# A change to a kernel

A Trainium2 kernel in Tile. Each change is traced through the code before it is run; then its result is given, and at the end why.

## The inputs

From the reference program:

~~~python
D_MODEL = 1024
BATCH = 1
SEQ = 1024
DEPTH = 2
D_MIX = 2 * D_MODEL
W_POOL = D_MIX // 4
W_FFT = D_MIX // 4
W_SSD = D_MIX // 4
W_ATTN = D_MIX - W_POOL - W_FFT - W_SSD
POOL_WINDOWS = (2, 4, 8, 16)
POOL_GC = W_POOL // len(POOL_WINDOWS)
SSD_HEAD_DIM = 64
SSD_HEADS = W_SSD // SSD_HEAD_DIM
SSD_GROUPS = 2
SSD_STATE = 128
CONV_K = 4
CONV_LEFT = 2
CONV_CH = W_SSD + 2 * SSD_GROUPS * SSD_STATE
CHUNK = 128
HEAD_DIM = 64
N_Q_HEADS = W_ATTN // HEAD_DIM
N_KV_HEADS = 2
Q_PER_KV = N_Q_HEADS // N_KV_HEADS
KV_W = N_KV_HEADS * HEAD_DIM
ROPE_AXIS_DIM = HEAD_DIM // 2
ROPE_THETA = 10000.0
GRID_W = 64
BLOCK_Q = CHUNK
N_META = 16
META_PAD = (-N_META) % CHUNK
NORM_EPS = 1e-6
SPLIT_SIZES = (W_POOL, W_POOL, W_FFT, W_FFT, CONV_CH, W_SSD, 2 * SSD_HEADS, W_ATTN, KV_W, KV_W, W_ATTN)
IN_COLS = sum(SPLIT_SIZES)
kernel_name = "hybrid_pool_fourier_ssd_gqa_encoder"
_drawn_inputs = setup_inputs
def setup_inputs(seed: int = 0) -> dict:
    key = jax.random.key(seed)
    ks = jax.random.split(key, 16)
    f32 = jnp.float32
    nrm = lambda k, shape, s: jax.random.normal(k, shape, f32) * s
    x = nrm(ks[0], (BATCH, SEQ, D_MODEL), 1.0)
    meta_tokens = nrm(ks[1], (N_META, D_MODEL), 1.0)
    norm_w = 1.0 + nrm(ks[2], (DEPTH, D_MODEL), 0.02)
    w_in = nrm(ks[3], (DEPTH, D_MODEL, IN_COLS), D_MODEL ** -0.5)
    w_out = nrm(ks[4], (DEPTH, D_MIX, D_MODEL), D_MIX ** -0.5)
    pool_w = nrm(ks[5], (DEPTH, len(POOL_WINDOWS), POOL_GC, POOL_GC), POOL_GC ** -0.5)
    pool_scale = 1.0 + nrm(ks[6], (DEPTH, W_POOL), 0.02)
    fourier_w = nrm(ks[7], (DEPTH, W_FFT, W_FFT), W_FFT ** -0.5)
    conv_w = nrm(ks[8], (DEPTH, CONV_K, CONV_CH), CONV_K ** -0.5)
    conv_b = nrm(ks[9], (DEPTH, CONV_CH), 0.02)
    dt0 = jnp.exp(jax.random.uniform(ks[10], (DEPTH, 2, SSD_HEADS), f32, np.log(1e-3), np.log(1e-1)))
    dt_bias = dt0 + jnp.log(-jnp.expm1(-dt0))
    a_log = jnp.log(jax.random.uniform(ks[11], (DEPTH, 2, SSD_HEADS), f32, 1.0, 16.0))
    d_skip = 1.0 + nrm(ks[12], (DEPTH, SSD_HEADS), 0.1)
    ssd_norm_w = 1.0 + nrm(ks[13], (DEPTH, W_SSD), 0.02)
    q_norm_w = 1.0 + nrm(ks[14], (DEPTH, HEAD_DIM), 0.02)
    k_norm_w = 1.0 + nrm(ks[15], (DEPTH, HEAD_DIM), 0.02)
    return {"x": x, "meta_tokens": meta_tokens, "norm_w": norm_w, "w_in": w_in, "w_out": w_out,
            "pool_w": pool_w, "pool_scale": pool_scale, "fourier_w": fourier_w,
            "conv_w": conv_w, "conv_b": conv_b, "dt_bias": dt_bias, "a_log": a_log,
            "d_skip": d_skip, "ssd_norm_w": ssd_norm_w, "q_norm_w": q_norm_w, "k_norm_w": k_norm_w}
def setup_inputs(seed=0):
    import zlib
    import numpy as np
    out = dict(_drawn_inputs(seed))
    spreads = {}
    factors = {'pool_scale': 8.0, 'conv_b': 2.744, 'ssd_norm_w': 4.53, 'q_norm_w': 8.0, 'k_norm_w': 8.0}
    for name, (base, spread) in spreads.items():
        noise = np.random.default_rng([zlib.crc32(name.encode()), seed]).standard_normal(out[name].shape)
        drawn = base * np.exp(spread * noise) if base else spread * noise
        out[name] = __import__('jax').numpy.asarray(drawn.astype(out[name].dtype))
    for name, factor in factors.items():
        out[name] = (out[name] * factor).astype(out[name].dtype)
    return out
~~~

## The kernel

This version passes the check below. Parts that the changes do not touch are left out, as marked.

~~~python
from contextlib import ExitStack
from itertools import islice
import numpy as np
import concourse.bass as bass
import concourse.tile as tile
from concourse import mybir
from concourse._compat import with_exitstack
F32 = mybir.dt.float32
F32R = mybir.dt.float32r
AF = mybir.ActivationFunctionType
ALU = mybir.AluOpType
AX = mybir.AxisListType
PSUM = bass.MemoryType.PSUM
# ... lines 14 to 16 left out
NM = 16
L = NM + SEQ
DEPTH = 2
EPS = 1e-6
CH = [(0, 348), (348, 346), (694, 346)]
SLOT = 1056
QC = 104
NQ = L // QC
# ... lines 25 to 28 left out
T_UP, T_GP, T_FA, T_FB, T_GF, T_XBC, T_Z, T_Q, T_K, T_V, T_GA = 0, 4, 8, 10, 12, 16, 24, 28, 32, 33, 34
NT = 38
V_NW, V_PS, V_CW, V_CB, V_SN, V_DS, V_QN, V_KN, V_DTB, V_AL = 0, 8, 12, 44, 52, 56, 60, 61, 62, 63
# ... lines 32 to 36 left out
def hybrid_trunk(ctx: ExitStack, tc: tile.TileContext, io, out, depth=DEPTH, taps=None):
    nc = tc.nc
    taps = taps or {}
    def tap(name, ap, idx=None):
        if name in taps:
            nc.sync.dma_start(taps[name] if idx is None else taps[name][idx], ap)
    const = ctx.enter_context(tc.tile_pool(name="const", bufs=1))
    bigp = ctx.enter_context(tc.tile_pool(name="bigp", bufs=1))
    wp = ctx.enter_context(tc.tile_pool(name="wp", bufs=2))
    smp = ctx.enter_context(tc.tile_pool(name="smp", bufs=2))
    psp = ctx.enter_context(tc.tile_pool(name="psp", bufs=2, space=PSUM))
    drp = ctx.enter_context(tc.tile_pool(name="drp", bufs=1, space=DRAM))
    ct = const.tile([128, NC], F32, name="ct")
    nc.sync.dma_start(ct, io["consts"])
    vecs = const.tile([128, DEPTH * NV], F32, name="vecs")
    nc.sync.dma_start(vecs, io["vecs"])
    ident = ct[:, C_ID:C_ID + 128]
    blk = ct[:, C_BLK:C_BLK + 128]
    ones = const.tile([128, 128], F32, name="ones")
# ... lines 56 to 74 stand in the diff
        nc.scalar.copy(hi, src)
        nc.vector.tensor_tensor(lo, src, f(hi), op=ALU.subtract)
    def mm3(out_ps, ah, al, bh, bl, start, stop):
        nc.tensor.matmul(out_ps, ah, bh, start=start, stop=False)
        nc.tensor.matmul(out_ps, ah, bl, start=False, stop=False)
        nc.tensor.matmul(out_ps, al, bh, start=False, stop=stop)
    def rstd(ssum, cw, n, tag="n"):
        lt = sm(tag)
        nc.scalar.activation(lt[:, :cw], ssum, AF.Ln, bias=epst, scale=1.0 / n)
        y = sm(tag)
        nc.scalar.activation(y[:, :cw], lt[:, :cw], AF.Exp, scale=-0.5)
        u = sm(tag)
        nc.scalar.activation(u[:, :cw], y[:, :cw], AF.Square)
        nc.vector.scalar_tensor_tensor(u[:, :cw], ssum, n * EPS, u[:, :cw], op0=ALU.add, op1=ALU.mult)
        nc.vector.tensor_scalar(u[:, :cw], u[:, :cw], -0.5 / n, 1.5, op0=ALU.mult, op1=ALU.add)
        nc.vector.tensor_tensor(y[:, :cw], y[:, :cw], u[:, :cw], op=ALU.mult)
# ... lines 91 to 93 left out
    def vec(l, col, n=1):
        return vecs[:, l * NV + col:l * NV + col + n]
    def prenorm(l, h):
        hh = [big(F32R) for _ in range(8)]
        hl = [big(F32R) for _ in range(8)]
        for c0, cw in CH:
            ss = ps("xx")
            for d in range(8):
                sq = sm()
                nc.scalar.activation(sq[:, :cw], h[d][:, c0:c0 + cw], AF.Square)
                nc.tensor.matmul(ss[:, :cw], ones, sq[:, :cw], start=(d == 0), stop=(d == 7))
            rs = rstd(ss[:, :cw], cw, D)
            for d in range(8):
                t = sm()
# ... lines 108 to 132 stand in the diff
        return t
    def spill(l, s, t0, n, key):
        dst = drp.tile([n, 128, L], F32, name=nm("gd"))
        s.gd[key] = dst
        for i in range(n):
            def evac(ci, c0, cw, p):
                t = sm("s")
                nc.scalar.copy(t[:, :cw], p)
                nc.sync.dma_start(dst[i, :, c0:c0 + cw], t[:, :cw])
            yield from proj(s, win(l, t0 + i), evac)
            yield
    def gate(s, key, i):
        g = big()
        nc.sync.dma_start(g[:, :L], s.gd[key][i])
# ... lines 147 to 176 stand in the diff
        nc.vector.memset(u[:, 0:8], 0.0)
        nc.vector.memset(u[:, 8 + L:16 + L], 0.0)
        yield from proj(s, win(l, T_UP + g), lambda ci, c0, cw, p: nc.scalar.copy(u[:, 8 + c0:8 + c0 + cw], p))
        yield
        gt = gate(s, "p", g)
        yield
        pw = sm()[:, :128]
        nc.sync.dma_start(pw, io["pool_w"][l, g])
        pws = sm(dt=F32R)
        pwh, pwl = pws[:, :128], pws[:, 128:256]
        split(pwh, pwl, pw)
        cur, m = u, 1
        while m < w:
            nxt = big()
            if m == 1:
                a, b = 1, 0
                lo, n = 1, L + 15
            else:
                a, b = m // 2, -(m // 2)
# ... lines 196 to 202 stand in the diff
        if e1:
            nc.vector.tensor_tensor(cur[:, 8 + L - e1:8 + L], cur[:, 8 + L - e1:8 + L], rc[:, 12:12 + e1], op=ALU.mult)
        o = big()
# ... lines 206 to 214 stand in the diff
    def fft_tables(l, s):
        cc = big()
        nc.sync.dma_start(cc[:, :1026], io["cc"])
        t = [big() for _ in range(4)]
        cN = t[2][0:1, 512:512 + 257]
        nc.sync.dma_start(cN, io["cn"])
# ... lines 221 to 223 left out
        nc.sync.dma_start(a[0], io["fw"][l, 0])
        nc.sync.dma_start(a[1], io["fw"][l, 1])
        nc.sync.dma_start(t[2][1:128, 0:512], io["fw"][l, 2, 1:128])
        nc.sync.dma_start(a[3], io["fw"][l, 3])
        nc.sync.dma_start(wn, io["fw"][l, 2, 0:1])
        we = [t[0][:, 512:1024], t[1][:, 512:1024]]
        wo = [a[2], a[3]]
        for i in range(2):
            nc.vector.tensor_tensor(we[i], a[i], a[2 + i], op=ALU.add)
            nc.vector.tensor_tensor(wo[i], a[i], a[2 + i], op=ALU.subtract)
        s.m1, s.m2 = [], []
        for c in range(2):
            p = ps("xx")
# ... lines 237 to 240 left out
            split(o[:, 0:512], o[:, 512:1024], p)
            s.m1.append(o)
        for c in range(2):
            p = ps("xx")
# ... lines 245 to 247 left out
            split(o[:, 0:512], o[:, 512:1024], p)
            s.m2.append(o)
        p = ps("xx")
        for m in range(2):
            nc.tensor.matmul(p[0:1, :], cc[:, m * 257 + 256:m * 257 + 257], we[m], start=(m == 0), stop=False)
        nc.tensor.matmul(p[0:1, :], cN[:, 256:257], wn, start=False, stop=True)
        s.mn = big(F32R)[0:1, :1024]
        split(s.mn[:, 0:512], s.mn[:, 512:1024], p[0:1, :])
        yield
# ... lines 257 to 274 stand in the diff
                    nc.vector.tensor_tensor(fo[:, 1:HALF], u[:, 1:HALF], u[:, HALF + 1:L][:, ::-1], op=ALU.add)
                else:
                    nc.vector.memset(fo[:, 0:1], 0.0)
                    nc.vector.tensor_tensor(fo[:, 1:HALF], u[:, 1:HALF], u[:, HALF + 1:L][:, ::-1], op=ALU.subtract)
                    if i == 0:
                        y = big()[0:1, 0:HALF + 1]
                        nc.vector.tensor_copy(y, u[0:1, 0:HALF + 1])
                        nc.vector.tensor_tensor(y[:, 1:HALF], u[0:1, 1:HALF], u[0:1, HALF + 1:L][:, ::-1], op=ALU.add)
                        ny = big(F32R)
                        s.nyh, s.nyl = ny[0:1, 0:HALF + 1], ny[0:1, 528:528 + HALF + 1]
                        split(s.nyh, s.nyl, y)
                n = HALF + 1 - kind
                r = big(F32R)
                split(r[:, 0:n], r[:, 528:528 + n], fo[:, 0:n])
                (s.fe, s.fo)[kind].append(r)
                yield
    def fft_inner(l, s):
        s.uc, s.us = [], []
        for n in range(5):
            n0 = n * 128
            for kind in range(2):
                nn = min(128, HALF + 1 - kind - n0)
                src, m = ((s.fe, s.m1), (s.fo, s.m2))[kind]
                p = ps("xx")
                for c in range(2):
                    mm3(p[:nn], src[c][:, n0:n0 + nn], src[c][:, 528 + n0:528 + n0 + nn], m[c][:, 0:512], m[c][:, 512:1024], c == 0, c == 1 and kind == 1)
                if kind == 0:
                    mm3(p[:nn], s.nyh[:, n0:n0 + nn], s.nyl[:, n0:n0 + nn], s.mn[:, 0:512], s.mn[:, 512:1024], False, True)
                o = big(F32R)
                split(o[:nn, 0:512], o[:nn, 512:1024], p[:nn])
                (s.uc, s.us)[kind].append(o)
            yield
    def fft_outer(l, s):
        y = [big() for _ in range(4)]
        for ki, (k0, kw) in enumerate(KCH):
# ... lines 310 to 314 left out
            for d in range(4):
                pa, pb = ps("xx"), ps("xx")
# ... lines 317 to 330 left out
        s.fy = y
# ... lines 332 to 335 left out
    def qk_chunk(l, s, wcol, c0, cw, p):
        raw = sm("q")
# ... lines 338 to 340 left out
        ss = ps("xx")
# ... lines 342 to 353 left out
    def att_kv(l, s):
        s.k1 = [big(F32R) for _ in range(2)]
        s.k3 = [big(F32R) for _ in range(2)]
        for v in range(2):
            nc.vector.memset(f(s.k3[v])[64:65, :L], 1.0)
        def evac(ci, c0, cw, p):
            r = qk_chunk(l, s, V_KN, c0, cw, p)
            cs = slice(c0, c0 + cw)
            for v in range(2):
                src = r[64 * v:64 * v + 64, :cw]
                nc.scalar.copy(s.k1[v][0:64, cs], src)
                nc.scalar.copy(s.k1[v][64:128, cs], src)
                nc.vector.tensor_tensor(s.k3[v][0:64, cs], src, f(s.k1[v])[64 * v:64 * v + 64, cs], op=ALU.subtract)
        yield from proj(s, win(l, T_K), evac)
        yield
        vt = yield from proj_copy(s, win(l, T_V))
        s.vt = [big(F32R)[:, :1024].rearrange("p (k v c) -> p k v c", v=2, c=128) for _ in range(2)]
        s.vt.append(wp.tile([128, 1, 2, 128], F32R, name=nm("vt"), tag="vt", bufs=1))
        for k0 in range(0, KT, 4):
            kn = min(4, KT - k0)
            rows = 128 if k0 < 8 else L - 1024
            p = ps("xx")
            for k in range(kn):
                nc.tensor.transpose(p[:rows, k * 128:k * 128 + 128], vt[:, (k0 + k) * 128:(k0 + k) * 128 + rows], ident)
            pv = p[:rows, :kn * 128].rearrange("p (k v c) -> p k v c", v=2, c=64)
            for v in range(2):
                hi = s.vt[k0 // 4][:rows, 0:kn, v, 0:64]
                lo = s.vt[k0 // 4][:rows, 0:kn, v, 64:128]
                split(hi, lo, pv[:, :, v])
        yield
    def att_q(l, s, t):
        s1 = [big(F32R) for _ in range(2)]
        def evac(ci, c0, cw, p):
            r = qk_chunk(l, s, V_QN, c0, cw, p)
            cs = slice(c0, c0 + cw)
            for e in range(2):
                src = r[64 * e:64 * e + 64, :cw]
                hi = s1[e][64 * e:64 * e + 64, cs]
                nc.scalar.copy(hi, src)
                nc.vector.tensor_tensor(s1[e][64 - 64 * e:128 - 64 * e, cs], src, f(hi), op=ALU.subtract)
        yield from proj(s, win(l, T_Q + t), evac)
        s.s1[t] = s1
        yield
    def att_max(l, s, t):
        s1, k1 = s.s1[t], s.k1[t // 2]
        mx = wp.tile([128, KT, 2, 3], F32, name=nm("mx"), tag="mx", bufs=2)
        nc.vector.memset(mx[:, KT - 1], 0.0)
        s.q2[t] = [big(F32R) for _ in range(2)]
        for e in range(2):
            nc.gpsimd.dma_start(s.q2[t][e][0:64, :L], s1[e][64 * e:64 * e + 64, :L])
        for e in range(2):
            for q in range(KT):
                qn = min(128, L - q * 128)
                for ci, (c0, cw) in enumerate(CH):
                    p = ps("sc")
                    nc.tensor.matmul(p[:qn, :cw], s1[e][:, q * 128:q * 128 + qn], k1[:, c0:c0 + cw], start=True, stop=True)
                    nc.vector.tensor_reduce(mx[:qn, q, e, ci:ci + 1], p[:qn, :cw], axis=AX.X, op=ALU.max)
                yield
        mneg = wp.tile([128, KT, 33], F32, name=nm("mneg"), tag="mneg", bufs=2)
        nc.vector.memset(mneg, 0.0)
        for e in range(2):
            nc.vector.tensor_reduce(mneg[:, :, 32 * e], mx[:, :, e], axis=AX.X, op=ALU.max, negate=True)
        for q0 in range(0, KT, 4):
            p = ps("xx")
            n = 0
            for q in range(q0, min(q0 + 4, KT)):
                qn = min(128, L - q * 128)
                nc.tensor.transpose(p[:33, n:n + qn], mneg[:qn, q, :], ident[:qn, :qn])
                n += qn
            for e in range(2):
                nc.scalar.copy(s.q2[t][e][64:65, q0 * 128:q0 * 128 + n], p[32 * e:32 * e + 1, :n])
        yield
    def att_main(l, s, t):
# ... lines 427 to 429 left out
        for c0, cw in CH:
            cs = slice(c0, c0 + cw)
            sums = None
            for e in range(2):
                r = slice(64 * e, 64 * e + 64)
                pv = ps("pv")
                acc = wp.tile([128, 348], F32, name=nm("acc"), tag="acc", bufs=2)
                first = None
                for k in range(KT):
                    kn = min(128, L - k * 128)
                    kr = slice(k * 128, k * 128 + kn)
                    p = ps("sc")
                    nc.tensor.matmul(p[:kn, :cw], k1[:, kr], s1[e][:, cs], start=True, stop=False)
                    nc.tensor.matmul(p[:kn, :cw], k3[0:65, kr], q2[e][0:65, cs], start=False, stop=True)
                    pf = wp.tile([128, 348], F32, name=nm("pf"), tag="pf", bufs=3)
                    ph = wp.tile([128, 348], F32R, name=nm("ph"), tag="ph", bufs=3)
                    pl = wp.tile([128, 348], F32R, name=nm("pl"), tag="pl", bufs=3)
                    nc.scalar.activation(pf[:kn, :cw], p[:kn, :cw], AF.Exp, scale=0.125)
                    nc.vector.tensor_copy(ph[:kn, :cw], pf[:kn, :cw])
                    nc.vector.tensor_tensor(pl[:kn, :cw], pf[:kn, :cw], f(ph)[:kn, :cw], op=ALU.subtract)
                    nc.tensor.matmul(pv[:, :cw], s.vt[k // 4][:kn, k % 4, v, :], ph[:kn, :cw], start=(k == 0), stop=False)
                    nc.tensor.matmul(pv[:, :cw], s.vt[k // 4][:kn, k % 4, v, :], pl[:kn, :cw], start=False, stop=(k == KT - 1))
                    if k == 0:
                        first = pf
                    elif k == 1:
                        nc.gpsimd.tensor_tensor(acc[:, :cw], first[:, :cw], pf[:, :cw], op=ALU.add)
                    else:
                        nc.gpsimd.tensor_tensor(acc[:kn, :cw], acc[:kn, :cw], pf[:kn, :cw], op=ALU.add)
                    yield
                if sums is None:
                    sums = ps("xx")
                nc.tensor.matmul(sums[r, :cw], ones[:, :64], acc[:, :cw], start=True, stop=True)
                top = sm("a")
# ... lines 463 to 480 stand in the diff
        nc.scalar.activation(e[R, :L], x[R, :L], AF.Abs)
        nc.scalar.activation(e[R, :L], e[R, :L], AF.Exp, scale=-1.0)
        nc.vector.tensor_scalar(u[R, :L], e[R, :L], 1.0, None, op0=ALU.add)
        nc.vector.scalar_tensor_tensor(e[R, :L], u[R, :L], 1.0, e[R, :L], op0=ALU.subtract, op1=ALU.subtract)
        nc.scalar.activation(u[R, :L], u[R, :L], AF.Ln)
        nc.vector.tensor_tensor(u[R, :L], u[R, :L], e[R, :L], op=ALU.subtract)
        nc.vector.scalar_tensor_tensor(dt[R, :L], x[R, :L], 0.0, u[R, :L], op0=ALU.max, op1=ALU.add)
        a = wp.tile([40, 1], F32, name=nm("a"), tag="a", bufs=1)
        nc.scalar.activation(a, vec(l, V_AL)[R], AF.Exp)
        nc.vector.tensor_scalar(a, a, -1.0, None, op0=ALU.mult)
        da = big()
        nc.vector.tensor_scalar(da[R, :L], dt[R, :L], a, None, op0=ALU.mult)
# ... lines 493 to 495 left out
        t1 = big()
        nc.vector.memset(t1[32:64, :L], 0.0)
        nc.vector.tensor_tensor_scan(t1[0:32, :L], scm[0:32, :L], da[0:32, :L], 0.0, op0=ALU.mult, op1=ALU.add)
        nc.vector.tensor_tensor_scan(t1[32:40, :L][:, ::-1], scm[32:40, :L], da[32:40, :L][:, ::-1], 0.0, op0=ALU.mult, op1=ALU.add)
        cs = t1[R, :L].rearrange("p (q t) -> p q t", t=QC)
        ce = wp.tile([40, NQ], F32, name=nm("ce"), tag="ce", bufs=1)
        nc.vector.tensor_copy(ce[0:32], cs[0:32, :, QC - 1])
        nc.vector.tensor_copy(ce[32:40], cs[32:40, :, 0])
        e3 = e[R, :L].rearrange("p (q t) -> p q t", t=QC)
        nc.vector.tensor_tensor(e3, ce.unsqueeze(2).broadcast_to([40, NQ, QC]), cs, op=ALU.subtract)
        nc.scalar.activation(e[R, :L], e[R, :L], AF.Exp)
        nc.vector.tensor_tensor(t1[64:104, :L], e[R, :L], dt[R, :L], op=ALU.mult)
        ecs = u
        nc.scalar.activation(ecs[R, :L], t1[R, :L], AF.Exp)
        dec = wp.tile([40, NQ], F32, name=nm("dec"), tag="dec", bufs=1)
        nc.scalar.activation(dec, ce, AF.Exp)
        csd = drp.tile([NQ, 2, 8, QC], F32, name=nm("csd"))
        ecd = drp.tile([NQ, 2, 8, QC], F32, name=nm("ecd"))
        ded = drp.tile([2, 8, NQ], F32, name=nm("ded"))
        for i, r in ((0, slice(0, 8)), (1, slice(32, 40))):
            nc.sync.dma_start(csd[:, i].rearrange("q r t -> r q t"), t1[r, :L].rearrange("p (q t) -> p q t", t=QC))
            nc.sync.dma_start(ecd[:, i].rearrange("q r t -> r q t"), ecs[r, :L].rearrange("p (q t) -> p q t", t=QC))
            nc.sync.dma_start(ded[i], dec[r])
        s.csd, s.ecd = csd, ecd
# ... lines 520 to 525 stand in the diff
                base = q
            o = (q - base) * 144
            nc.tensor.transpose(p[:QC, o:o + 104], t1[:104, q * QC:(q + 1) * QC], ident[:104, :104])
            nc.tensor.transpose(p[:QC, o + 104:o + 144], dt[:40, q * QC:(q + 1) * QC], ident[:40, :40])
            if q % 3 == 2 or q == NQ - 1:
# ... lines 531 to 535 left out
                s.tok += [t[:QC, o + 144 * i:o + 144 * i + 144] for i in range(n)]
        yield
    def ssd_conv(l, s, t):
        x = big()
        nc.vector.memset(x[:, 0:2], 0.0)
# ... lines 541 to 547 stand in the diff
        yield
    def ssd_tok(s, q):
        qs = slice(q * QC, (q + 1) * QC)
        px = ps("sc")
        for j in range(4):
            nc.tensor.transpose(px[:QC, j * 128:j * 128 + 128], s.xbc[j][:, qs], ident)
# ... lines 554 to 572 stand in the diff
            d = s.decb[:, i, :, q].rearrange("p (a j) -> p j a", j=4)
            for a in range(2):
# ... lines 575 to 609 stand in the diff
            px, bt = ssd_tok(s, q)
            xx = big()
            xt, xw = xx[:QC, :512], xx[:QC, 512:1024]
            nc.scalar.copy(xt, px[:QC])
# ... lines 614 to 659 stand in the diff
            s.z.append(gate(s, "z", j))
        yield
    def ssd_fin(l, s):
        for c0, cw in CH:
# ... lines 664 to 670 stand in the diff
                nc.tensor.matmul(ss[:, :cw], ones, sq[:, :cw], start=(j == 0), stop=(j == 3))
# ... lines 672 to 678 stand in the diff
        for g in gens:
            for _ in g:
                pass
    def weave(*streams):
        st = [[iter(g), n, 0] for g, n in streams]
        while st:
            x = min(st, key=lambda x: (x[2] + 0.5) / x[1])
            x[2] += 1
            if next(x[0], StopIteration) is StopIteration:
                st.remove(x)
            else:
                yield
# ... lines 691 to 723 stand in the diff
        run(fft_outer(l, s), mark="fft outer")
        run(fft_mix(l, s), mark="fft mix")
# ... lines 726 to 745 stand in the diff
    return b.astype(np.uint32).view(np.float32)
def _constants():
    f32 = np.float32
    c = np.zeros((128, NC), f32)
# ... lines 750 to 760 left out
    sc = 1.0 / np.sqrt(float(L) * 512.0)
    m = np.arange(257)
    ang = 2 * np.pi / 512 * ((m[:, None] * m[None, :]) % 512)
    cm, sn = np.cos(ang) * sc, np.sin(ang) * sc
# ... lines 765 to 769 left out
    dl = np.zeros((2, 5, 128, 1048), f32)
# ... lines 771 to 778 left out
    rows = np.repeat(np.arange(16, dtype=f32), 64)
    cols = np.tile(np.arange(64, dtype=f32), 16)
    z = np.zeros(NM, f32)
    rows, cols = np.concatenate([z, rows]), np.concatenate([z, cols])
# ... lines 783 to 790 left out
def _layout(i):
# ... lines 792 to 795 left out
    cols = [np.arange(s0, s0 + 128) for s0 in starts]
# ... lines 797 to 801 left out
    cols = np.concatenate(cols)
    w1 = w_in[:, :, cols].reshape(DEPTH, 8, 128, NT, 128).transpose(0, 3, 2, 1, 4)
    perm = np.array([0, 2, 4, 6, 1, 3, 5, 7])
    r40 = np.concatenate([perm] * 4 + [8 + perm])
    wdt = w_in[:, :, o_dt + r40].reshape(DEPTH, 8, 128, 40).transpose(0, 2, 1, 3)
    w2 = a["w_out"].reshape(DEPTH, 4, 4, 128, 8, 128).transpose(0, 1, 4, 3, 2, 5)
    fw = a["fourier_w"]
    rows = np.concatenate([np.arange(256), [256], np.arange(511, 384, -1), np.arange(384, 256, -1)])
# ... lines 810 to 817 left out
    xT = np.concatenate([a["meta_tokens"], a["x"][0]], 0).T
# ... lines 819 to 821 left out
def kernel(**inputs):
# ... lines 823 to 826 left out
    io = {k: nc.dram_tensor(k, v.shape, mybir.dt.from_np(v.dtype), kind="ExternalInput").ap() for k, v in arrays.items()}
# ... lines 828 to 832 left out
~~~

## The check

Each version is built for the chip and then run in the instruction-level simulator with its race detector on. The run must end, and the outputs must be finite and agree with the reference within bounds. A version can fail by a data race, a semaphore race, a deadlock, NaN or inf, wrong values, a read of memory that it has not written, or a refusal by the build. The simulator fills memory that was never written with NaN and refuses most reads of bytes that still belong to an earlier tile. Tile gives a tile its slot at its first write; tiles of one tag take their slots in the order in which the code first writes them, while other ready work may be reordered; a deadlock over slots is found when the kernel is built.

## Change 1, to the kernel above

~~~diff
--- before.py
+++ after.py
@@ -56,19 +56,20 @@
     nc.vector.memset(ones, 1.0)
     epst = const.tile([128, 1], F32, name="epst")
     nc.vector.memset(epst, EPS)
-    NBIG = 33
+    NBIG = 32
+    WB = (3, 5)
     uid = [0]
     def nm(s):
         uid[0] += 1
         return f"{s}{uid[0]}"
     def big(dt=F32):
         return bigp.tile([128, SLOT], dt, name=nm("big"), tag="big", bufs=NBIG)
-    SMB = {"n": 5, "q": 5, "s": 2, "a": 3, "c": 2}
+    SMB = {"n": 5, "q": 5, "s": 3, "a": 3, "c": 2}
     def sm(tag="n", dt=F32):
-        return smp.tile([128, 348], dt, name=nm("sm"), tag="sm" + tag, bufs=SMB[tag])
+        return smp.tile([128, 348], dt, name=nm("sm" + tag), tag="sm" + tag, bufs=SMB[tag])
     PSB = {"mm": 2, "sc": 3, "pv": 1, "xx": 2}
     def ps(tag):
-        return psp.tile([128, 512], F32, name=nm("ps"), tag=tag, bufs=PSB[tag])
+        return psp.tile([128, 512], F32, name=nm("ps" + tag), tag=tag, bufs=PSB[tag])
     def f(ap):
         return ap.bitcast(F32)
     def split(hi, lo, src):
@@ -108,25 +109,27 @@
                 nc.vector.scalar_tensor_tensor(t[:, :cw], h[d][:, c0:c0 + cw], vec(l, V_NW + d), rs[:, :cw], op0=ALU.mult, op1=ALU.mult)
                 split(hh[d][:, c0:c0 + cw], hl[d][:, c0:c0 + cw], t[:, :cw])
         return hh, hl
-    def wsplit(raw, kk, cols=128):
-        wh = wp.tile([128, 8, 128], F32R, name=nm("wh"), tag="wh", bufs=2)
-        wl = wp.tile([128, 8, 128], F32R, name=nm("wl"), tag="wl", bufs=2)
-        split(wh[:, :kk, :cols], wl[:, :kk, :cols], raw)
-        return wh, wl
-    def wraw(src, kk, cols=128):
-        w = wp.tile([128, 8, 128], F32, name=nm("wr"), tag="wr", bufs=2)
-        nc.sync.dma_start(w[:, :kk, :cols], src)
-        return w[:, :kk, :cols]
+    def wsplit(raws, cols=128):
+        r = []
+        for raw in raws:
+            wh = wp.tile([128, 4, 128], F32R, name=nm("wh"), tag="wh", bufs=WB[1])
+            wl = wp.tile([128, 4, 128], F32R, name=nm("wl"), tag="wl", bufs=WB[1])
+            split(wh[:, :, :cols], wl[:, :, :cols], raw)
+            r += [(wh[:, k, :cols], wl[:, k, :cols]) for k in range(4)]
+        return r
+    def wraw(src, cols=128):
+        w = wp.tile([128, 4, 128], F32, name=nm("wr"), tag="wr", bufs=WB[0])
+        nc.sync.dma_start(w[:, :, :cols], src)
+        return w[:, :, :cols]
     def proj(s, w, evac, cols=128):
-        wh, wl = w
         for ci, (c0, cw) in enumerate(CH):
             p = ps("mm")
             for k in range(8):
-                mm3(p[:cols, :cw], wh[:, k, :cols], wl[:, k, :cols], s.hh[k][:, c0:c0 + cw], s.hl[k][:, c0:c0 + cw], k == 0, k == 7)
+                mm3(p[:cols, :cw], *w[k], s.hh[k][:, c0:c0 + cw], s.hl[k][:, c0:c0 + cw], k == 0, k == 7)
             evac(ci, c0, cw, p[:cols, :cw])
             yield
     def win(l, t):
-        return wsplit(wraw(io["w1"][l, t], 8), 8)
+        return wsplit([wraw(io["w1"][l, t, :, 4 * i:4 * i + 4]) for i in range(2)])
     def proj_copy(s, w, off=0):
         t = big()
         yield from proj(s, w, lambda ci, c0, cw, p: nc.scalar.copy(t[:, off + c0:off + c0 + cw], p))
@@ -147,30 +150,35 @@
         return silu_(g)
     def silu_(t):
         nc.scalar.activation(t[:, :L], t[:, :L], AF.Silu)
+        tc.keep_in_program_order(nc.scalar.preload_act_table_set("natural_log_exp_and_others"))
         return t
     def outproj(l, g, mixed, src, dst, keep=None):
         mh = [big(F32R) for _ in range(4)]
         ml = [big(F32R) for _ in range(4)]
-        for k in range(4):
+        for c0, cw in CH:
+            for k in range(4):
+                split(mh[k][:, c0:c0 + cw], ml[k][:, c0:c0 + cw], mixed[k][:, c0:c0 + cw])
+        for d in range(8):
+            rows = slice(d * 128, d * 128 + 128)
+            w = wsplit([wraw(io["w2"][l, g, d])])
+            if keep is not None and src is not None:
+                nc.sync.dma_start(keep[d][:, :L], src[rows])
             for c0, cw in CH:
-                split(mh[k][:, c0:c0 + cw], ml[k][:, c0:c0 + cw], mixed[k][:, c0:c0 + cw])
-        yield
-        for d in range(8):
-            if keep is not None:
-                ht = keep[d]
-            else:
-                ht = big()
-            if src is not None:
-                nc.sync.dma_start(ht[:, :L], src(d))
-            wh, wl = wsplit(wraw(io["w2"][l, g, d], 4), 4)
-            for c0, cw in CH:
+                if keep is None:
+                    ht = sm("s")[:, :cw]
+                    nc.sync.dma_start(ht, src[rows, c0:c0 + cw])
+                else:
+                    ht = keep[d][:, c0:c0 + cw]
                 p = ps("mm")
                 for k in range(4):
-                    mm3(p[:, :cw], wh[:, k], wl[:, k], mh[k][:, c0:c0 + cw], ml[k][:, c0:c0 + cw], k == 0, k == 3)
-                nc.vector.tensor_tensor(ht[:, c0:c0 + cw], ht[:, c0:c0 + cw], p[:, :cw], op=ALU.add)
-            if dst is not None:
-                nc.sync.dma_start(dst(d), ht[:, dst.c0:L] if hasattr(dst, "c0") else ht[:, :L])
-            yield
+                    mm3(p[:, :cw], *w[k], mh[k][:, c0:c0 + cw], ml[k][:, c0:c0 + cw], k == 0, k == 3)
+                nc.vector.tensor_tensor(ht, ht, p[:, :cw], op=ALU.add)
+                if dst is not None and keep is None:
+                    nc.sync.dma_start(dst[rows, c0:c0 + cw], ht)
+                yield
+            if dst is not None and keep is not None:
+                skip = L - dst.shape[1]
+                nc.sync.dma_start(dst[rows], keep[d][:, skip:L])
     def pool_group(l, s, g):
         w = WINDOWS[g]
         u = big()
@@ -196,7 +204,6 @@
                 lo, n = m, L + 16 - 2 * m
             nc.gpsimd.tensor_tensor(nxt[:, lo:lo + n], cur[:, lo - (1 if m == 1 else m // 2):lo - (1 if m == 1 else m // 2) + n], cur[:, lo + (0 if m == 1 else m // 2):lo + (0 if m == 1 else m // 2) + n], op=ALU.add)
             cur, m = nxt, 2 * m
-        dh, dl = big(F32R), big(F32R)
         rc = ct[:, C_RC + 24 * g:C_RC + 24 * g + 24]
         e0, e1 = w // 2, w // 2 - 1
         nc.vector.tensor_tensor(cur[:, 8:8 + e0], cur[:, 8:8 + e0], rc[:, 0:e0], op=ALU.mult)
@@ -206,9 +213,10 @@
         for c0, cw in CH:
             d = sm()
             nc.vector.scalar_tensor_tensor(d[:, :cw], cur[:, 8 + c0:8 + c0 + cw], 1.0 / w, u[:, 8 + c0:8 + c0 + cw], op0=ALU.mult, op1=ALU.subtract)
-            split(dh[:, c0:c0 + cw], dl[:, c0:c0 + cw], d[:, :cw])
+            dh, dl = sm(dt=F32R), sm(dt=F32R)
+            split(dh[:, :cw], dl[:, :cw], d[:, :cw])
             p = ps("xx")
-            mm3(p[:, :cw], pwh, pwl, dh[:, c0:c0 + cw], dl[:, c0:c0 + cw], True, True)
+            mm3(p[:, :cw], pwh, pwl, dh[:, :cw], dl[:, :cw], True, True)
             nc.vector.scalar_tensor_tensor(o[:, c0:c0 + cw], p[:, :cw], vec(l, V_PS + g), gt[:, c0:c0 + cw], op0=ALU.mult, op1=ALU.mult)
         s.mix[g] = o
         yield
@@ -257,18 +265,20 @@
     def fft_proj(l, s):
         s.fe, s.fo = [], []
         for i in range(2):
-            a = wraw(io["w1"][l, T_FA + i], 8)
-            b = wraw(io["w1"][l, T_FB + i], 8)
             e_, o_ = big(), big()
             e = e_[:, :1024].rearrange("p (k c) -> p k c", c=128)
             o = o_[:, :1024].rearrange("p (k c) -> p k c", c=128)
-            nc.vector.tensor_tensor(e, a, b, op=ALU.add)
-            nc.vector.tensor_tensor(o, a, b, op=ALU.subtract)
-            if i == 0:
-                nc.vector.tensor_copy(e[:, :, 0:1], a[:, :, 0:1])
-                nc.vector.tensor_copy(o[:, :, 0:1], b[:, :, 0:1])
+            for k in (0, 4):
+                a = wraw(io["w1"][l, T_FA + i, :, k:k + 4])
+                b = wraw(io["w1"][l, T_FB + i, :, k:k + 4])
+                ek, ok = e[:, k:k + 4], o[:, k:k + 4]
+                nc.vector.tensor_tensor(ek, a, b, op=ALU.add)
+                nc.vector.tensor_tensor(ok, a, b, op=ALU.subtract)
+                if i == 0:
+                    nc.vector.tensor_copy(ek[:, :, 0:1], a[:, :, 0:1])
+                    nc.vector.tensor_copy(ok[:, :, 0:1], b[:, :, 0:1])
             for kind, w in ((0, e), (1, o)):
-                u = yield from proj_copy(s, wsplit(w, 8))
+                u = yield from proj_copy(s, wsplit([w[:, 0:4], w[:, 4:8]]))
                 fo = big()
                 if kind == 0:
                     nc.vector.tensor_copy(fo[:, 0:HALF + 1], u[:, 0:HALF + 1])
@@ -463,18 +473,19 @@
                 nc.scalar.copy(top[r, :cw], pv[0:64, :cw])
                 nc.vector.tensor_tensor(o[r, cs], top[r, :cw], pv[64:128, :cw], op=ALU.add)
                 yield
-            ri = sm("a")
-            nc.vector.reciprocal(ri[:, :cw], sums[:, :cw])
-            nc.vector.tensor_tensor(o[:, cs], o[:, cs], ri[:, :cw], op=ALU.mult)
+            ri, rn = sm("a"), sm("a")
+            nc.scalar.activation(ri[:, :cw], sums[:, :cw], AF.Ln)
+            nc.scalar.activation(ri[:, :cw], ri[:, :cw], AF.Exp, scale=-1.0)
+            nc.vector.tensor_tensor(rn[:, :cw], ri[:, :cw], sums[:, :cw], op=ALU.mult)
+            nc.vector.scalar_tensor_tensor(ri[:, :cw], rn[:, :cw], 2.0, ri[:, :cw], op0=ALU.subtract, op1=ALU.mult)
+            nc.vector.scalar_tensor_tensor(o[:, cs], ri[:, :cw], -1.0, o[:, cs], op0=ALU.mult, op1=ALU.mult)
         g = silu_((yield from proj_copy(s, win(l, T_GA + t))))
         nc.vector.tensor_tensor(o[:, :L], o[:, :L], g[:, :L], op=ALU.mult)
         s.mix[12 + t] = o
         yield
     def ssd_dt(l, s):
-        raw = wp.tile([128, 8, 128], F32, name=nm("wr"), tag="wr", bufs=2)
-        nc.sync.dma_start(raw[:, :, :40], io["wdt"][l])
         x = big()
-        yield from proj(s, wsplit(raw[:, :, :40], 8, 40),
+        yield from proj(s, wsplit([wraw(io["wdt"][l, :, k:k + 4], 40) for k in (0, 4)], 40),
              lambda ci, c0, cw, p: nc.scalar.activation(x[:40, c0:c0 + cw], p, AF.Identity, bias=vec(l, V_DTB)[:40]), cols=40)
         e, u, dt = big(), big(), big()
         R = slice(0, 40)
@@ -520,6 +531,7 @@
         s.decb = wp.tile([128, 2, 8, NQ], F32, name=nm("decb"), tag="decb", bufs=1)
         nc.sync.dma_start(s.decb, ded.rearrange("a r q -> (a r q)").partition_broadcast(128))
         s.tok = []
+        nc.vector.tensor_scalar(t1[0:40, :L], t1[0:40, :L], -1.0, None, op0=ALU.mult)
         for q in range(NQ):
             if q % 3 == 0:
                 p = ps("xx")
@@ -541,7 +553,7 @@
         nc.vector.memset(x[:, 2 + L:4 + L], 0.0)
         yield from proj(s, win(l, T_XBC + t), lambda ci, c0, cw, p: nc.scalar.copy(x[:, 2 + c0:2 + c0 + cw], p))
         y = big()
-        nc.vector.tensor_scalar(y[:, :L], x[:, 0:L], vec(l, V_CW + t), vec(l, V_CB + t), op0=ALU.mult, op1=ALU.add)
+        nc.scalar.activation(y[:, :L], x[:, 0:L], AF.Identity, bias=vec(l, V_CB + t), scale=vec(l, V_CW + t))
         for j in range(1, 4):
             nc.vector.scalar_tensor_tensor(y[:, :L], x[:, j:j + L], vec(l, V_CW + 8 * j + t), y[:, :L], op0=ALU.mult, op1=ALU.add)
         s.xbc[t] = silu_(y)
@@ -554,19 +566,18 @@
         pb = ps("xx")
         for g in range(2):
             nc.tensor.transpose(pb[:QC, g * 128:g * 128 + 128], s.xbc[4 + g][:, qs], ident)
-        bt = sm()[:QC, :256]
+        bt = sm("q")[:QC, :256]
         nc.scalar.copy(bt, pb[:QC, :256])
         return px, bt
     def hv(ap):
         return ap.rearrange("p (j a c) -> p j a c", a=2, c=64)
-    def ssd_state(s, i, q, px, bt, st, xw):
+    def ssd_state(s, i, q, x, bt, st, xw, new):
         w = s.tok[q][:, 64 + 32 * i:72 + 32 * i].rearrange("p (a j) -> p j a", j=4)
         for a in range(2):
-            nc.vector.tensor_tensor(hv(xw)[:, :, a], hv(px[:QC])[:, :, a], w[:, :, a].unsqueeze(2).broadcast_to([QC, 4, 64]), op=ALU.mult)
+            nc.vector.tensor_tensor(hv(xw)[:, :, a], hv(x[:QC])[:, :, a], w[:, :, a].unsqueeze(2).broadcast_to([QC, 4, 64]), op=ALU.mult)
         p = ps("pv")
         for g in range(2):
             nc.tensor.matmul(p[:, g * 256:g * 256 + 256], bt[:, g * 128:g * 128 + 128], xw[:, g * 256:g * 256 + 256], start=True, stop=True)
-        new = s.st[i][:, 512 * (q % 2):512 * (q % 2) + 512]
         if st is None:
             nc.scalar.copy(new, p)
         else:
@@ -575,35 +586,29 @@
                 nc.gpsimd.tensor_tensor(hv(new)[:, :, a], hv(st)[:, :, a], d[:, :, a].unsqueeze(2).broadcast_to([128, 4, 64]), op=ALU.mult)
             nc.vector.tensor_tensor(new, new, p, op=ALU.add)
         return new
-    def ssd_off(s, i, q, st, tag, e):
+    def ssd_off(s, q, st, tag):
         qs = slice(q * QC, (q + 1) * QC)
         p = ps(tag)
         for j in range(4):
             nc.tensor.matmul(p[:, j * QC:(j + 1) * QC], st[:, j * 128:j * 128 + 128], s.xbc[6 + j // 2][:, qs], start=True, stop=True)
-        e = e[:, :4 * QC].rearrange("p (j t) -> p j t", t=QC)
-        for a in range(2):
-            nc.sync.dma_start(e[64 * a:64 * a + 64], s.ecd[q, i, 4 * a:4 * a + 4].partition_broadcast(64))
-        return p[:, :4 * QC].rearrange("p (j t) -> p j t", t=QC), e
+        return p[:, :4 * QC]
     def ssd_bwd(l, s):
-        s.y = [big() for _ in range(4)]
-        s.st = [big(), big()]
+        s.sb = {}
         st = None
-        for q in range(NQ - 1, -1, -1):
-            qs = slice(q * QC, (q + 1) * QC)
-            if st is None:
-                for j in range(4):
-                    nc.gpsimd.memset(s.y[j][:, qs], 0.0)
-            else:
-                p, e = ssd_off(s, 1, q, st, "xx", big())
-                for j in range(4):
-                    nc.vector.tensor_tensor(s.y[j][:, qs], p[:, j], e[:, j], op=ALU.mult)
-            if q > 0:
-                px, bt = ssd_tok(s, q)
-                st = ssd_state(s, 1, q, px, bt, st, big()[:QC, :512])
+        for q in range(NQ - 1, 0, -1):
+            px, bt = ssd_tok(s, q)
+            xw = big()[:QC, :512]
+            if q % 2:
+                t = big()
+            st = ssd_state(s, 1, q, px, bt, st, xw, t[:, 512 * (q % 2):512 * (q % 2) + 512])
+            s.sb[q - 1] = st
             yield
     def ssd_fwd(l, s):
         st = None
+        sf = big()
+        s.y = [s.xbc[j] for j in range(4)]
         mf, mb = ct[:QC, C_MF:C_MF + QC], ct[:QC, C_MB:C_MB + QC]
+        vr = lambda t: t[:, :8 * QC].rearrange("p (r t) -> p r t", t=QC)
         for q in range(NQ):
             qs = slice(q * QC, (q + 1) * QC)
             tok = s.tok[q]
@@ -614,46 +619,45 @@
             pc = ps("xx")
             for g in range(2):
                 nc.tensor.matmul(pc[:QC, g * QC:(g + 1) * QC], s.xbc[4 + g][:, qs], s.xbc[6 + g][:, qs], start=True, stop=True)
-            cf = sm()[:QC, :2 * QC].rearrange("p (g t) -> p g t", t=QC)
-            cb = sm()[:QC, :2 * QC].rearrange("p (g t) -> p g t", t=QC)
+            cf = sm("q")[:QC, :2 * QC].rearrange("p (g t) -> p g t", t=QC)
+            cb = sm("q")[:QC, :2 * QC].rearrange("p (g t) -> p g t", t=QC)
             pcv = pc[:QC, :2 * QC].rearrange("p (g t) -> p g t", t=QC)
             nc.vector.tensor_tensor(cf, pcv, mf.unsqueeze(1).broadcast_to([QC, 2, QC]), op=ALU.mult)
             nc.vector.tensor_tensor(cb, pcv, mb.unsqueeze(1).broadcast_to([QC, 2, QC]), op=ALU.mult)
-            rf, rb = big(), big()
-            vr = lambda t: t[:QC, :8 * QC].rearrange("p (r t) -> p r t", t=QC)
-            nc.sync.dma_start(vr(rf), s.csd[q, 0].partition_broadcast(QC))
-            nc.sync.dma_start(vr(rb), s.csd[q, 1].partition_broadcast(QC))
-            rf, rb = vr(rf), vr(rb)
-            ee = vr(big())
-            gg = vr(big())
+            rf, rb = vr(big()[:QC]), vr(big()[:QC])
+            nc.sync.dma_start(rf, s.csd[q, 0].partition_broadcast(QC))
+            nc.sync.dma_start(rb, s.csd[q, 1].partition_broadcast(QC))
+            e = vr(big())
+            for a in range(2):
+                nc.sync.dma_start(e[64 * a:64 * a + 64].rearrange("p (i j) t -> p i j t", i=2), s.ecd[q, :, 4 * a:4 * a + 4].partition_broadcast(64))
             for r in range(8):
-                nc.vector.tensor_scalar(rb[:, r], rb[:, r], tok[:, 32 + r:33 + r], None, op0=ALU.subtract)
-                nc.vector.scalar_tensor_tensor(ee[:, r], rf[:, r], tok[:, r:r + 1], rb[:, r], op0=ALU.subtract, op1=ALU.min)
-            nc.scalar.activation(ee, ee, AF.Exp)
+                nc.scalar.activation(rb[:, r], rb[:, r], AF.Identity, bias=tok[:, 32 + r:33 + r])
+                nc.vector.scalar_tensor_tensor(rf[:, r], rf[:, r], tok[:, r:r + 1], rb[:, r], op0=ALU.add, op1=ALU.min)
+            nc.scalar.activation(rf, rf, AF.Exp)
             for r in range(8):
                 g = (r % 4) // 2
-                nc.vector.tensor_scalar(gg[:, r], cb[:, g], tok[:, 136 + r:137 + r], None, op0=ALU.mult)
-                nc.vector.scalar_tensor_tensor(gg[:, r], cf[:, g], tok[:, 104 + r:105 + r], gg[:, r], op0=ALU.mult, op1=ALU.add)
-            nc.gpsimd.tensor_tensor(gg, gg, ee, op=ALU.mult)
+                nc.scalar.activation(rb[:, r], cb[:, g], AF.Copy, scale=tok[:, 136 + r:137 + r])
+                nc.vector.scalar_tensor_tensor(rb[:, r], cf[:, g], tok[:, 104 + r:105 + r], rb[:, r], op0=ALU.mult, op1=ALU.add)
+            nc.gpsimd.tensor_tensor(rb, rb, rf, op=ALU.mult)
+            if q > 0:
+                pf = ssd_off(s, q, st, "pv")
+                nc.vector.tensor_tensor(e[:, 0:4], pf.rearrange("p (j t) -> p j t", t=QC), e[:, 0:4], op=ALU.mult)
+            if q < NQ - 1:
+                pb = ssd_off(s, q, s.sb[q], "sc")
+                nc.vector.tensor_tensor(e[:, 4:8], pb.rearrange("p (j t) -> p j t", t=QC), e[:, 4:8], op=ALU.mult)
+            if 0 < q < NQ - 1:
+                nc.gpsimd.tensor_tensor(e[:, 0:4], e[:, 0:4], e[:, 4:8], op=ALU.add)
+            y = e[:, 4:8] if q == 0 else e[:, 0:4]
             pd = ps("xx")
             for r in range(8):
                 a, j = r // 4, r % 4
                 h = 2 * j + a
-                nc.tensor.matmul(pd[64 * a:64 * a + 64, j * QC:(j + 1) * QC], xt[:, h * 64:h * 64 + 64], gg[:, r], start=True, stop=True)
-            pdv = pd[:, :4 * QC].rearrange("p (j t) -> p j t", t=QC)
-            if st is not None:
-                eb = big()
-                p, e = ssd_off(s, 0, q, st, "pv", eb)
-                tmp = eb[:, 512:512 + 4 * QC].rearrange("p (j t) -> p j t", t=QC)
-                nc.vector.tensor_tensor(tmp, p, e, op=ALU.mult)
-                nc.vector.tensor_tensor(tmp, tmp, pdv, op=ALU.add)
-                for j in range(4):
-                    nc.gpsimd.tensor_tensor(s.y[j][:, qs], s.y[j][:, qs], tmp[:, j], op=ALU.add)
-            else:
-                for j in range(4):
-                    nc.vector.tensor_tensor(s.y[j][:, qs], s.y[j][:, qs], pdv[:, j], op=ALU.add)
+                nc.tensor.matmul(pd[64 * a:64 * a + 64, j * QC:(j + 1) * QC], xt[:, h * 64:h * 64 + 64], rb[:, r], start=True, stop=True)
+            nc.vector.tensor_tensor(y, y, pd[:, :4 * QC].rearrange("p (j t) -> p j t", t=QC), op=ALU.add)
+            for j in range(4):
+                nc.vector.scalar_tensor_tensor(s.y[j][:, qs], s.xbc[j][:, qs], vec(l, V_DS + j), y[:, j], op0=ALU.mult, op1=ALU.add)
             if q < NQ - 1:
-                st = ssd_state(s, 0, q, xt, bt, st, xw)
+                st = ssd_state(s, 0, q, xt, bt, st, xw, sf[:, 512 * (q % 2):512 * (q % 2) + 512])
             yield
     def ssd_z(l, s):
         for j in range(4):
@@ -664,7 +668,6 @@
             cs = slice(c0, c0 + cw)
             ss = ps("xx")
             for j in range(4):
-                nc.vector.scalar_tensor_tensor(s.y[j][:, cs], s.xbc[j][:, cs], vec(l, V_DS + j), s.y[j][:, cs], op0=ALU.mult, op1=ALU.add)
                 nc.vector.tensor_tensor(s.y[j][:, cs], s.y[j][:, cs], s.z[j][:, cs], op=ALU.mult)
                 sq = sm()
                 nc.scalar.activation(sq[:, :cw], s.y[j][:, cs], AF.Square)
@@ -672,7 +675,7 @@
             rs = rstd(ss[:, :cw], cw, 512)
             for j in range(4):
                 nc.vector.scalar_tensor_tensor(s.y[j][:, cs], s.y[j][:, cs], vec(l, V_SN + j), rs[:, :cw], op0=ALU.mult, op1=ALU.mult)
-        yield
+            yield
     def run(*gens, mark=None):
         if MARKS is not None and mark:
             MARKS.append((mark, len(nc.cur_bb.bb.instructions)))
@@ -691,33 +694,30 @@
     def chain(*gens):
         for g in gens:
             yield from g
-    def dsrc(t):
-        return lambda d: t[d * 128:(d + 1) * 128, :]
+    nc.scalar.preload_act_table_set("natural_log_exp_and_others")
     h = [big() for _ in range(8)]
     for d in range(8):
         nc.sync.dma_start(h[d][:, :L], io["xT"][d * 128:(d + 1) * 128, :])
-    hsrc = dsrc(io["xT"])
+    hsrc = io["xT"]
     for l in range(depth):
         s = S()
         s.mix, s.s1, s.q2, s.xbc, s.z, s.gd = {}, {}, {}, {}, [], {}
         s.hh, s.hl = prenorm(l, h)
         for d in range(8):
             tap(f"hn{l}", f(s.hh[d])[:, :L], d)
-        run(att_kv(l, s), att_q(l, s, 0), att_max(l, s, 0), mark="kvq")
         fill = chain(spill(l, s, T_GP, 4, "p"), spill(l, s, T_GF, 4, "f"), spill(l, s, T_Z, 4, "z"))
+        run(weave((chain(att_kv(l, s), att_q(l, s, 0), att_max(l, s, 0)), 28), (islice(fill, 9), 9)), mark="kvq")
         for t in range(4):
             side = [att_q(l, s, t + 1), att_max(l, s, t + 1)] if t < 3 else []
-            run(weave((att_main(l, s, t), 64), (chain(*side), 24), (islice(fill, 12), 12)), mark=f"att{t}")
+            run(weave((att_main(l, s, t), 64), (chain(*side), 24), (islice(fill, 7), 7)), mark=f"att{t}")
         d0 = drp.tile([D, L], F32, name=nm("hd"))
         d1 = drp.tile([D, L], F32, name=nm("hd"))
         for t in range(4):
             tap(f"mix{l}", s.mix[12 + t][:, :L], 12 + t)
-        run(outproj(l, 3, [s.mix[12 + t] for t in range(4)], hsrc, dsrc(d0)), mark="out att")
-        run(*[pool_group(l, s, g) for g in range(4)], mark="pool")
+        run(weave((outproj(l, 3, [s.mix[12 + t] for t in range(4)], hsrc, d0), 24), (chain(*[pool_group(l, s, g) for g in range(4)]), 20)), mark="out att, pool")
         for t in range(4):
             tap(f"mix{l}", s.mix[t][:, :L], t)
-        run(outproj(l, 0, [s.mix[t] for t in range(4)], dsrc(d0), dsrc(d1)), mark="out pool")
-        run(fft_proj(l, s), mark="fft proj")
+        run(weave((outproj(l, 0, [s.mix[t] for t in range(4)], d0, d1), 24), (fft_proj(l, s), 16)), mark="out pool, fft proj")
         run(ssd_dt(l, s), mark="dt")
         run(*[ssd_conv(l, s, t) for t in range(8)], mark="conv")
         run(fft_tables(l, s), fft_inner(l, s), mark="fft inner")
@@ -726,20 +726,17 @@
         for t in range(4):
             tap(f"mix{l}", s.fy[t][:, :L], 4 + t)
         run(ssd_bwd(l, s), mark="bwd")
-        run(ssd_fwd(l, s), mark="fwd")
         h = [big() for _ in range(8)]
-        run(outproj(l, 1, s.fy, dsrc(d1), None, h), mark="out fft")
+        run(weave((ssd_fwd(l, s), 10), (outproj(l, 1, s.fy, d1, None, h), 24)), mark="fwd, out fft")
         run(ssd_z(l, s), ssd_fin(l, s), mark="fin")
         for t in range(4):
             tap(f"mix{l}", s.y[t][:, :L], 8 + t)
         if l < depth - 1:
             d2 = drp.tile([D, L], F32, name=nm("hd"))
-            hsrc = dsrc(d2)
-            run(outproj(l, 2, s.y, None, hsrc, h), mark="outproj(l, 2, s.y, None, hsrc, h))")
+            hsrc = d2
+            run(outproj(l, 2, s.y, None, d2, h), mark="out ssd")
         else:
-            fin = dsrc(out)
-            fin.c0 = NM
-            run(outproj(l, 2, s.y, None, fin, h), mark="outproj(l, 2, s.y, None, fin, h))")
+            run(outproj(l, 2, s.y, None, out, h), mark="out ssd")
 def _rnd12(x):
     b = np.ascontiguousarray(x, np.float32).view(np.uint32).astype(np.uint64)
     b = (b + 0x7FF + ((b >> 12) & 1)) & 0xFFFFF000
~~~

### Trace

1. Hunks in order.
- `NBIG` 33→32, `sms` slots 2→3, names.
- `wsplit`/`wraw` use [128,4,128] halves: `wr` 3 slots, `wh`/`wl` 5 each.
- `silu_` adds a table preload.
- `outproj` is chunked through `sm("s")` and uses `skip`.
- `pool_group` moves `dh`,`dl` to tag "n".
- `fft_proj` loads half weights.
- `att_main` replaces the reciprocal with Ln/Exp plus one Newton step.
- `ssd_dt` uses half weights and negates `t1[0:40]`.
- `ssd_conv`'s first tap moves to ScalarE.
- `bt`, `cf`, `cb` move to tag "q".
- `ssd_bwd` keeps states in `s.sb`.
- `ssd_fwd` merges both directions and writes in place into `s.xbc`.
- `ssd_fin` loses the skip term.
- The driver has new weaves.

2. SBUF per partition. Old weight tags: 3×2×4096 = 24576 B. New: 13×2048 = 26624 B (+2048). One more `sm` slot adds about 1408 B. One fewer `big` slot removes 4224 B. Net is about −770 B, so space shrinks.

3. Weight slots. `win` makes 2 `wr` tiles and 2 each of `wh` and `wl`. In the attention weave three streams can hold projections, but `att_main` projects only after about 60 of 64 yields. At that point `att_q` is long done and `fill` holds 2, so 4 ≤ 5. Readers of each tile are traced within the next three yields of its stream and need only "mm" banks freed by their own evacuation. `fft_proj` holds `a`,`b` together, 2 ≤ 3, with no yield between load and use. Both are consumed by the add, subtract and copies before the next pair is needed.

4. Does `fill` finish? Each spilled tile yields 3 times in `proj` plus once, so 12×4 = 48 yields. The passing code takes `islice(fill, 12)` four times, which gives 48 and confirms the count. The new code takes 9 + 4×7 = 37 items. `islice` stops after n items regardless of the weave weight, and `fill` is not run anywhere later in the printed driver.

5. Position at item 37.
- "p" takes items 1–16 and "f" takes 17–32.
- "z" tile 0 takes 33–36.
- Item 37 is "z" tile 1, chunk 0: `evac` stores `dst[1, :, 0:348]`, then `proj` yields.
- Never traced: `dst[1, :, 348:1040]`, and all of `dst[2]` and `dst[3]`.
- `s.gd["z"] = dst` was set at item 33, so no KeyError arises in the trace.

6. Who reads those bytes? `ssd_z` runs `s.z.append(gate(s, "z", j))` for j = 0..3, and `gate` does `nc.sync.dma_start(g[:, :L], s.gd[key][i])`. For j=0 all 1040 columns are written. For j=1 columns 348..1039 have no writer, and for j=2,3 nothing has one. Earlier stores wrote to the tile itself. The read therefore reaches never-written DRAM bytes in layer 0 on every schedule. If those bytes come back as NaN fill, `silu_` carries them into `s.z`. Then `s.y[j] * s.z[j]`, the `ones` matmul into `ss`, and `rstd` spread them to every column, since j=2,3 are NaN throughout. They then reach `h` and `out`.

7. Abandoned generator. The `wh`/`wl` tiles of "z" tile 1 have the chunk-0 matmuls as last readers, so they are released after those. No slot is leaked, and the trace builds past this point.

8. Tag "n" in `pool_group`, 5 slots, in first-write order.
- `pw` is #1 and is dead after the split.
- `pws` is #2 and is read by `mm3` in all three chunks.
- Chunk 0: `d` #3, `dh` #4, `dl` #5.
- Chunk 1: `d` takes `pw`'s slot. `dh` takes the slot of `d` #3, which was freed after the chunk-0 split. `dl` takes one freed by the chunk-0 `mm3`.
- Peak need is `pws` + 3 = 4 ≤ 5, provided slots come from a free pool as described rather than by strict rotation.
- `outproj` uses "s", not "n", so the weave adds none. No cycle appears.

9. `big` slots, 32, at the likely peaks.
- Attention: `hh`/`hl` 16, `k1`/`k3` 4, `vt` 2, `s1`/`q2` for two heads-pairs up to 8, `mix`/`o` up to 4. Lines 427–429 and 342–353 are left out, so the exact peak cannot be formed.
- The passing code ran with 33 there. The margin after losing one slot is not shown, so a slot deadlock remains possible.
- "fwd, out fft": `xbc` 8, `sb` 5, `tok` 2, `sf` 1, per chunk `xx`,`rf`,`rb`,`e` 4, `mh`/`ml` 8, and `h` growing to 8 while `sb` shrinks. At q=0 the count is 8+5+2+1+8 = 24 and 1 `h`, plus 4 `fy` until the split, plus 4. Some work waits on `fy` release, but those splits come at `outproj`'s first step.
- Later, `h` gains one tile per three yields. At q=5, roughly 4 `h` tiles are live against 3 `sb` and 2 `tok`: 8+3+2+1+4+8+4 = 30. At q=9: 8+0+1+1+4+8+8 = 30. This is tight but within 32.

10. `ssd_bwd`. At q=9 (odd) `t` is new and half 1 is written as `sb[8]`. At q=8 half 0 of the same tile is written as `sb[7]`, reading half 1. At q=1 a new `t` gives `sb[0]`. `ssd_fwd` reads `sb[0..8]` for q < 9, and all of these are set. `new` is in SBUF, so the GpSimd operand is legal.

11. `ssd_fwd` arithmetic.
- `t1[0:40]` is negated after the `csd` stores, `ecs` and the `t1[64:104]` product are traced; Tile orders those accesses.
- `tok` then holds −cs, so the bias add and `op0=ALU.add` reproduce the old subtraction.
- `e[:,0:4]` is direction 0 and `e[:,4:8]` is direction 1. At q=0 only the backward part is used, and at q=9 only the forward part.
- The in-place write to `xbc[j][:, qs]` follows `ssd_tok`'s read of the same columns.
- The `e` DMA has four dimensions with a broadcast. The Trainium skill does not say whether that form is refused.
- PSUM: "pv" is used by `pf`, then by the state, in sequence. "sc" holds `px` and `pb`, 2 of 3.

12. Reciprocal: ri·s − 2, times ri, times −1 gives ri(2 − ri·s), the Newton step. It has one PSUM input per VectorE instruction. Tag "a" holds `top`, `ri`, `rn` within 3 slots.

13. `outproj`. `skip` is 1040−1024 = 16 for `out` and 0 for `d2`. With `keep` set and `src=None`, `h` was filled by the earlier call. The `d0` reads follow its writes.

14. Weighing. The unwritten part of `s.gd["z"]` is read on every schedule in layer 0. A build-time slot deadlock or a refusal of the new calls would come earlier but is only possible. The simulator fills never-written memory with NaN, and these DRAM bytes belong to no earlier tile, so the read likely proceeds and NaN appears in `gate`'s Silu and onward. A direct flag of the unwritten read is the close alternative. The forecast is failure by NaN.

Verdict before the run: it produces NaN or inf (chance of passing: 2 in 100).

### Result

The version produced NaN or inf.

~~~text
NonfiniteError: gd1493_5512 has 88576 nan elements, 66.53846153846153%
~~~

## Trying a fix

Steps 4 to 6 found it. 88576 NaN elements are 692 × 128, and 66.538 percent makes the named block 128 × 1040: `dst[1]` of "z" without chunk 0. A repair must supply the missing 11 of 48 `fill` items before `ssd_z`; raising the four slices does so.

~~~diff
--- before.py
+++ after.py
@@ -710,5 +710,5 @@
         for t in range(4):
             side = [att_q(l, s, t + 1), att_max(l, s, t + 1)] if t < 3 else []
-            run(weave((att_main(l, s, t), 64), (chain(*side), 24), (islice(fill, 7), 7)), mark=f"att{t}")
+            run(weave((att_main(l, s, t), 64), (chain(*side), 24), (islice(fill, 10), 10)), mark=f"att{t}")
         d0 = drp.tile([D, L], F32, name=nm("hd"))
         d1 = drp.tile([D, L], F32, name=nm("hd"))
~~~

The slices now offer 9 + 4 × 10 = 49 items for 48, so all twelve spilled tiles are stored before any `gate` reads them. No `big` tile is added. Each of `wh` and `wl` still holds at most 4 tiles of 5, two for the attention stream and two for `fill`. The denser weave could upset left-out lines, and the merged `ssd_fwd` may hide a second fault. Both seem unlikely, since its arithmetic holds in the trace. Chance of passing: 88 in 100.

The patched version passed the check.

The run confirms that the woven stores close the fault; the patched version was not run on a chip. It cures the fault and keeps the weave, giving up no part of the change. "the missing 11 of 48 `fill` items" is one too many: the last store is traced at item 47, so 10 more suffice. Draining the rest with `run(fill)` after the attention loop would also mend it.

## Why change 1 failed

`islice` draws a fixed number of items, and code of the generator beyond the last one drawn is never traced, so no wait can stand in for a missing store. The checker's rule that unwritten memory holds NaN makes it visible. Before the change, `islice(fill, 12)` in four rounds reached the end.

A chip would be harmed too, as the code settles: eight of the twelve z-gate chunks per layer are never computed, and leftover DRAM contents would pass through Silu and multiply `s.y` (not run).

The trace in hindsight. Steps 4–6 decided it.

Step 9 is false in "3 `sb`" at q=5: `sb[5]`/`sb[6]` and `sb[7]`/`sb[8]` share two tiles, so that term is 2. Its "roughly 4 `h`" is one short: with weights 10 and 24 the weave draws 13 items of `outproj` before q=5, so 5 `h` tiles are loaded, and the sum is 30 again. Its peaks rested on left-out lines.

Steps 6 and 14 followed NaN through Silu to `out`; the message names the `gd` tensor itself, so that spread was not shown.

The failing version built and ran, which settles the doubts on "n" slots (step 8), `big` slots (step 9) and refusal of the `e` DMA (step 11). These doubts named no second fault, and the patched version keeps those lines.

To carry over. When a change alters the `islice` counts that drain a shared generator, add up the items drawn and compare them with the generator's yields, then check that every chunk a later load reads has a traced store.
